# A change to a kernel

A Trainium2 kernel in raw Bass. Each change is traced through the code before it is run; then its result is given, and at the end why.

## The inputs

From the reference program:

~~~python
D_MODEL = 1024
BATCH = 1
SEQ = 512
DEPTH = 1
D_FF = 2816
D_PLE = 256
D_GMLP = D_MODEL
N_SGU_GROUPS = 4
CHUNK = 128
D_POOL = D_MODEL
POOL_WINDOWS = (2, 4, 8, 16)
N_POOL_GROUPS = len(POOL_WINDOWS)
D_IN = 2 * D_GMLP + D_POOL + 2 * D_MODEL
EPS = 1e-6
PLE_DIM = 256
D_MIX = D_MODEL
HEAD_DIM = 64
RMS_EPS = 1e-6
CONV_W = D_MIX // 4
CONV_K = 3
NSA_HEADS = 6
NSA_KV_HEADS = 2
NSA_GROUP = NSA_HEADS // NSA_KV_HEADS
NSA_W = NSA_HEADS * HEAD_DIM
NSA_KV_W = NSA_KV_HEADS * HEAD_DIM
CMP_BLOCK = 32
CMP_STRIDE = 16
SLC_BLOCK = 64
SLC_TOPK = 16
WIN = 512
Q_BLOCK = 128
FORCE_SCORE = 1e4
DIL_PAIRS = ((128, 1), (512, 4), (2048, 16))
DIL_HEADS_PER_PAIR = 2
DIL_HEADS = DIL_HEADS_PER_PAIR * len(DIL_PAIRS)
DIL_W = DIL_HEADS * HEAD_DIM
DIL_BLOCK = 128
IN_SIZES = ((CONV_W,) * 4
            + (NSA_W,) + (NSA_KV_W,) * 6
            + (NSA_HEADS * 3, NSA_W)
            + (DIL_W,) * 4)
D_IN_2 = sum(IN_SIZES)
_drawn_inputs = setup_inputs
def setup_inputs(seed=0):
    out = dict(first_inputs(seed))
    for name, value in second_inputs(seed + 1).items():
        if name != "x":
            out[name + "_2"] = value
    return out
def setup_inputs(seed=0):
    import zlib
    import numpy as np
    out = dict(_drawn_inputs(seed))
    spreads = {}
    factors = {'ffn1_pre_g': 4.346,
     'ffn1_post_g': 6.114,
     'mix_pre_g': 3.965,
     'sgu_norm_g': 23.774,
     'sgu_b': 8.0,
     'pool_scale': 6.094,
     'mix_post_g': 4.649,
     'ffn2_pre_g': 7.28,
     'ffn2_post_g': 8.0,
     'ple_pre_g': 8.0,
     'ple_post_g': 5.193,
     'norm_mix_2': 3.697,
     'conv_b_2': 34.098,
     'cmp_pe_2': 3.257,
     'p_2': 4.297,
     'w_ple_gate_2': 6.116,
     'w_ple_proj_2': 4.275}
    for name, (base, spread) in spreads.items():
        noise = np.random.default_rng([zlib.crc32(name.encode()), seed]).standard_normal(out[name].shape)
        drawn = base * np.exp(spread * noise) if base else spread * noise
        out[name] = __import__('jax').numpy.asarray(drawn.astype(out[name].dtype))
    for name, factor in factors.items():
        out[name] = (out[name] * factor).astype(out[name].dtype)
    return out
~~~

## The kernel

This version passes the check below. Parts that the changes do not touch are left out, as marked.

~~~python
from contextlib import ExitStack
import concourse.bass as bass
from concourse import mybir
F32 = mybir.dt.float32
F32R = mybir.dt.float32r
BF16 = mybir.dt.bfloat16
ALU = mybir.AluOpType
ACT = mybir.ActivationFunctionType
AX = mybir.AxisListType.X
T = 512
D = 1024
KD = D // 128
# ... lines 13 to 15 left out
SLOTS = 4
# ... lines 17 to 22 left out
        self.sem, self.at, self.n = sem, {}, 0
    def event(self, key, by=1):
        self.n += by
        self.at[key] = self.n
        return self.sem, by
class Idle:
    def then_inc(self, sem, by):
        return self
class Engine:
    def __init__(self, e):
        self.e, self.met = e, {}
    def wait_ge(self, signal, key):
# ... lines 35 to 42 stand in the diff
        return self.e.activation(*a, **kw) if self.e else Idle()
    def tensor_copy(self, *a):
        return self.e.tensor_copy(*a) if self.e else Idle()
    def tensor_tensor(self, *a):
        return self.e.tensor_tensor(*a) if self.e else Idle()
# ... lines 48 to 65 left out
    def dma_start(self, *a):
        return self.e.dma_start(*a) if self.e else Idle()
# ... lines 68 to 77 left out
def two_blocks(nc, A, out):
    ctx = ExitStack()
    with ctx:
        base, top = 16512, 229344
        place = {"at": base}
        def at(name, shape, dt, offset):
            return nc.alloc_sbuf_tensor_at(name, shape, dt, offset=offset)
# ... lines 85 to 93 left out
        h, _ = sb("h", [128, KD, T], F32)
        xh, _ = sb("xh", [128, KD, T], F32R)
        xl, _ = sb("xl", [128, KD, T], F32R)
        ah, ah_o = sb("ah", [128, KD, T], F32R)
        al, al_o = sb("al", [128, KD, T], F32R)
        bh, bh_o = sb("bh", [128, KD, T], F32R)
        bl, bl_o = sb("bl", [128, KD, T], F32R)
        f, f_o = sb("f", [128, KD, T], F32)
        raw, raw_o = sb("raw", [128, SLOTS, 1024], F32)
        wlo = at("wlo", [128, SLOTS, 1024], F32R, raw_o)
        whi, _ = sb("whi", [128, SLOTS, 1024], F32R)
        act_t, _ = sb("act_t", [128, 4, T], F32)
        tmp_t, _ = sb("tmp_t", [128, 4, T], F32)
        sq_t, sq_o = sb("sq_t", [128, 2, T], F32)
        rpre, _ = sb("rpre", [128, T], F32)
        rtok, _ = sb("rtok", [128, 4], F32)
        m_o = place["at"]
        place["at"] += 12 * 1024
        vnt, vnt_o = sb("vnt", [128, 4, 256], F32)
        ident, _ = sb("ident", [128, 128], F32)
        ones, _ = sb("ones", [128, 128], F32)
        cols, _ = sb("cols", [128, 96], F32)
        half, _ = sb("half", [128, 16], F32)
        mcaus, _ = sb("mcaus", [128, 4, 128], BF16)
        mband, _ = sb("mband", [128, 2, 128], BF16)
        md4, _ = sb("md4", [128, 4, 128], BF16)
        md16, _ = sb("md16", [128, 4, 128], BF16)
        mcmp, _ = sb("mcmp", [128, 4, 31], F32)
        eps, _ = sb("eps", [128, 1], F32)
        inv, _ = sb("inv", [128, 16], F32)
        gates, _ = sb("gates", [128, 4, 18], F32)
        mv, _ = sb("mv", [128, 4, 2], F32)
        bnst, _ = sb("bnst", [128, 4, 2, 6], F32)
        lnr, _ = sb("lnr", [128, 4], F32)
        rows, _ = sb("rows", [96, 128], F32)
        post, _ = sb("post", [128, 16], F32)
        poolw = at("poolw", [128, 4, 2, 256], F32, m_o)
        poolw_lo = at("poolw_lo", [128, 4, 512], F32R, m_o)
# ... lines 132 to 142 stand in the diff
        csum = at("csum", [128, 2, 528], F32, f_o + 8448)
        diff = at("diff", [128, KD, T], F32, bl_o)
        prow = at("prow", [128, 4, 256], F32, bh_o + 6 * 2048)
        qn = at("qn", [128, 3, T], F32, bh_o)
# ... lines 147 to 173 left out
        G = [ctx.enter_context(nc.psum_tensor(f"G{i}", [128, T], F32)) for i in range(4)]
        X = [ctx.enter_context(nc.psum_tensor(f"X{i}", [128, T], F32)) for i in range(4)]
# ... lines 176 to 179 left out
        tmps = [tmp_t[:, i, :] for i in range(4)]
        sqs = [sq_t[:, i, :] for i in range(2)]
        every = []
        def signal(name):
            every.append(Signal(ctx.enter_context(nc.semaphore(name))))
            return every[-1]
# ... lines 186 to 188 left out
        ws_in, sgub_in, poolw_in, p_in = signal("ws_in"), signal("sgub_in"), signal("poolw_in"), signal("p_in")
        w1_in, w2_in, pe_in, out_done = signal("w1_in"), signal("w2_in"), signal("pe_in"), signal("out_done")
        unit_read, acc_done, turned = signal("unit_read"), signal("acc_done"), signal("turned")
        sum_done, spread_done, prep_mm = signal("sum_done"), signal("spread_done"), signal("prep_mm")
        f_turned = signal("f_turned")
# ... lines 194 to 199 stand in the diff
        w_lo, x_lo, h_done, f_scaled = signal("w_lo"), signal("x_lo"), signal("h_done"), signal("f_scaled")
        r_done, diag_dve, rpre_done, mixed = signal("r_done"), signal("diag_dve"), signal("rpre_done"), signal("mixed")
        pt_dve, normed_dve = signal("pt_dve"), signal("normed_dve")
        scaled, h_summed = signal("scaled"), signal("h_summed")
        stored, nm_done, p_scaled = signal("stored"), signal("nm_done"), signal("p_scaled")
        const, gated_done, summed, pool_done = signal("const"), signal("gated_done"), signal("summed"), signal("pool_done")
        units = []
        plan = {}
        end_of = {}
        def add_units(group, pieces_of, nk, wid, ends):
            first = len(units)
            for k0 in range(0, nk, 2):
                units.append((pieces_of(k0, min(2, nk - k0)), min(2, nk - k0), wid))
            plan[group] = (first, nk, wid)
            end_of[len(units) - 1] = (group, ends)
        def plain(w, parts, row0=0):
            def pieces(k0, n):
                o, got = 0, []
                for c0, c1 in parts:
                    src = w[row0 + k0 * 128:row0 + (k0 + n) * 128, c0:c1].rearrange("(k p) c -> p k c", p=128)
                    got.append((0, 128, 0, n, o, c1 - c0, src))
# ... lines 221 to 235 stand in the diff
        ffn_units("ffn1", A["ffn1_w_gate"][0], A["ffn1_w_up"][0], A["ffn1_w_down"][0])
        win = A["w_in"][0]
        halves("v", win, KD, D)
# ... lines 239 to 283 left out
        def wout_pieces(c0):
            def part(p0, p1, k, r0):
                return (p0, p1, k, 1, 0, 512, wout2[r0:r0 + p1 - p0, c0:c0 + 512].rearrange("p (k c) -> p k c", k=1))
            def pieces(k0, n):
                got = []
                for i, k in enumerate(out2_k[k0:k0 + n]):
                    if 2 <= k < 5:
                        got += [part(64 * g, 64 * g + 64, i, 256 + 192 * g + 64 * (k - 2)) for g in range(2)]
                    else:
                        got.append(part(0, 128, i, k * 128))
                return got
# ... lines 295 to 297 left out
        for c in range(2):
            halves("pg2", A["w_ple_gate_2"][0], KD, 0, (c,))
            if c == 0:
                halves("pp2", A["w_ple_proj_2"][0], 2)
# ... lines 302 to 307 stand in the diff
            return whi[:, n % SLOTS, :], wlo[:, n % SLOTS, :]
        colat, r = {}, 0
        for name, n in COLS:
# ... lines 311 to 313 left out
            return cols[:, colat[name] + m:colat[name] + m + 1]
        def tiles_of(hi, lo, key, n=KD, first=0):
            return [(hi[:, first + k, :], lo[:, first + k, :], (key, k)) for k in range(n)]
# ... lines 317 to 326 stand in the diff
                ahead(first + u // 2)
                for ti in range(tiles):
                    if ti in pumps:
                        pump(background)
                    if hooks and (u, ti) in hooks:
                        hooks[u, ti]()
# ... lines 333 to 335 left out
        TURNS = [[DIL + 8 * r_ + p for p in turn] for r_ in range(3) for turn in ((0, 1), (2, 3), (4,), (5,), (6,), (7,))]
# ... lines 337 to 372 left out
        def ft(i, c):
            return ftok[:, i, c * 512:(c + 1) * 512]
        def part(k, half):
# ... lines 376 to 381 stand in the diff
        def tensor(pe):
            background = []
            g_free = [[] for _ in range(4)]
            def ready(signal, key, half):
                pe.wait_ge(signal, (*key, half) if key[0] in HALVED else key)
            def gemm(group, x, tiles, by_token=False, order=None, pumps=(), hooks=None, ks=None, head=False, tail=False, banks=G, by_k=False):
                first, nk, wid = plan[group]
                order = order or list(range(tiles))
# ... lines 390 to 455 left out
            def tail_hooks(st, u):
                return {(u, 3, "mid"): lambda: turn_f(st, 0)}
# ... lines 458 to 467 left out
            def total(st, j, sq, first=False, end=False):
                if first and st in x0_after:
                    pe.wait_ge(rooted, x0_after[st])
                for i in range(4):
                    t = pe.matmul(X[0][:, i:i + 1], sq(i), ones[:, 0:1], first and i == 0, end and i == 3)
                t.then_inc(*sum_done.event((st, j)))
# ... lines 474 to 495 left out
            def prepare():
# ... lines 497 to 511 left out
                for n, d in enumerate((4, 16)):
                    oh = scr[0:d, 1, n * 128:n * 128 + 128]
                    pe.wait_ge(const, ("onehot", n))
                    if n:
                        pe.wait_ge(scaled, "ws")
# ... lines 517 to 532 stand in the diff
            pe.wait_ge(const, "ident")
            fill(2)
            pe.wait_ge(g_in, "g")
            pe.transpose(X[2][:, 0:8], rows[0:8, :], ident[0:8, 0:8]).then_inc(*prep_mm.event("g"))
# ... lines 537 to 540 left out
            hooks = pre_hooks("s0")
# ... lines 542 to 546 left out
            for c in range(2):
                gemm(("v", c), XT["x1"], 4, by_token=True, head=c == 0,
                     hooks=head_hooks("p1", True, pre_hooks("s1")) if c == 0 else None)
# ... lines 550 to 611 left out
            def embed(p, load):
                for k in range(2):
                    pe.wait_ge(p_in, p)
# ... lines 615 to 621 stand in the diff
            ffn("ffn2", XT["x2"], "p3", head_hooks("p2", False, pre_hooks("s2")), (3,), head=True)
            drain(background)
            gemm(("pg", 0), XT["x3"], 4, by_token=True, head=True, hooks=head_hooks("p3", True, pre_hooks("s3")))
            g_free[:] = [[(activated, ("pg", 0, i))] for i in range(4)]
            gemm(("pg", 1), XT["x3"], 4, by_token=True)
            for i in range(4):
                for c in range(2):
                    n = plan["pp", c][0]
                    bank = G[(2 * i + c) % 4]
# ... lines 631 to 635 left out
                    for k in range(2):
                        hi, lo, key = PT["p"][k]
# ... lines 638 to 937 left out
        def scalar(act):
            background = []
            split = {"n": 0, "reach": 0}
            def split_hi():
# ... lines 942 to 947 stand in the diff
                if n == LAST[0]:
                    act.wait_ge(acc_done, (("out2", 1), OUT2_ORDER[1][-1]))
                act.activation(parts_of(n)[0][:, 0:size], raw[:, n % SLOTS, 0:size], ACT.Copy).then_inc(*w_hi.event(n))
            def ahead(n):
                while split["n"] <= min(n + split["reach"], len(units) - 1):
                    split_hi()
            def operand(x, k, src):
                hi, _, key = x[k]
                act.activation(hi, src, ACT.Copy).then_inc(*x_hi.event(key))
            def root_f(st, i, bias=None):
# ... lines 958 to 960 left out
                act.activation(rpost[:, i:i + 1], ss1[:, i:i + 1], ACT.Sqrt, bias=bias0[:, i:i + 1] if bias is None else bias,
                               scale=1.0 / D).then_inc(*rooted.event((st, i)))
            def square_f(st, c, i):
                n = 4 * c + i
                if n > 1:
                    act.wait_ge(squared, (st, (n - 2) // 4, (n - 2) % 4))
                act.activation(sqs[n % 2], ft(i, c), ACT.Square,
                               accum_out=(ss1 if c else ss0)[:, i:i + 1]).then_inc(*squared.event((st, c, i)))
# ... lines 969 to 1023 left out
            def start_hi(k):
                act.wait_ge(h_done, ("x0", k))
                act.wait_ge(scaled, "g")
                act.activation(xh[:, k, :], hs[k], ACT.Copy, scale=col("ffn1_pre_g", k)).then_inc(*x_hi.event(("x0", k)))
            def root(st, key):
                act.wait_ge(sum_done, (st, key))
                act.activation(rtok[:, :], X[0][:, 0:4], ACT.Sqrt, bias=eps[:, 0:1], scale=1.0 / D).then_inc(*rooted.event(st))
            def sqrt_soon():
# ... lines 1032 to 1060 stand in the diff
                    root_f(post, i)
                cross(post, pre, gain, head, factor)
            def split_half(n, kk):
                act.wait_ge(raw_in[n], n)
                act.activation(whi[:, n, kk * 512:(kk + 1) * 512], raw[:, n, kk * 512:(kk + 1) * 512],
                               ACT.Copy).then_inc(*w_hi.event(n if kk else (n, "half")))
# ... lines 1067 to 1440 left out
        def vector(dve):
            background = []
            split = {"n": 0, "reach": 0}
            def split_lo():
                n = split["n"]
# ... lines 1446 to 1451 stand in the diff
            def ahead(n):
                while split["n"] <= min(n + split["reach"], len(units) - 1):
                    split_lo()
            def operand(x, k, src):
                hi, lo, key = x[k]
                dve.wait_ge(x_hi, key)
                dve.tensor_tensor(lo, src, hi.bitcast(F32), ALU.subtract).then_inc(*x_lo.event(key))
            def operand_scaled(x, k, gain):
                hi, lo, key = x[k]
# ... lines 1461 to 1598 left out
            def prepare():
# ... lines 1600 to 1610 left out
                dve.tensor_copy(wst[:, :, :].rearrange("p g s -> p (g s)"), X[2][:, :]).then_inc(*scaled.event("ws"))
# ... lines 1612 to 1614 left out
                for n in range(2):
                    dve.wait_ge(prep_mm, ("onehot", n))
                    dve.tensor_scalar(scr[:, 0, 128 + n * 128:256 + n * 128], X[3 - n][:, n * 128:n * 128 + 128], -1.0, -NEG,
                                      ALU.add, ALU.mult).then_inc(*scaled.event(("md", n)))
# ... lines 1619 to 1632 stand in the diff
                            if g >= 2:
                                dve.wait_ge(gated_done, (name, g - 2, p))
                            elif name == "ffn2" and g == 1:
                                dve.wait_ge(x_lo, ("p", p))
                            dve.wait_ge(rpre_done, st)
                            dve.tensor_tensor(acts[slot], G[p][:, :], rpre[:, :], ALU.mult).then_inc(*scaled.event((name, g, p)))
# ... lines 1639 to 1649 stand in the diff
            def start_lo(k):
                operand_scaled(XT["x0"], k, "ffn1_pre_g")
            dve.wait_ge(prep_mm, "g")
            dve.tensor_copy(cols[:, 0:8], X[2][:, 0:8]).then_inc(*scaled.event("g"))
            dve.wait_ge(scaled, "g")
            def split_half(n, kk):
                dve.wait_ge(w_hi, n if kk else (n, "half"))
# ... lines 1657 to 1802 left out
                dve.tensor_copy(ft(i, c), G[i][:, :]).then_inc(*f_scaled.event(("wo", c, i)))
# ... lines 1804 to 1827 left out
                dve.tensor_copy(rpre[:, :], X[0][:, :]).then_inc(*rpre_done.event("s4"))
# ... lines 1829 to 2164 left out
        def gpsimd(pool):
            background = []
            def ahead(n):
                pass
# ... lines 2169 to 2178 left out
            def pieces(dst, src, sig, key):
                pool.dma_start(dst, src).then_inc(*sig.event(key, 16))
            def prepare():
# ... lines 2182 to 2188 stand in the diff
                                           compare_op=ALU.is_ge, fill=0.0, base=0)
                t.then_inc(*const.event("ws"))
                for t in range(15):
                    k = pool.memset(inv[:, t:t + 1], 1.0 / (t + 1))
                k.then_inc(*const.event("inv"))
# ... lines 2194 to 2211 left out
                for n, d in enumerate((4, 16)):
# ... lines 2213 to 2215 left out
                    pool.affine_select(out=oh, in_=oh, compare_op=ALU.not_equal, fill=1.0, base=0,
                                       pattern=[[0, 128 // d], [1, d]], channel_multiplier=-1).then_inc(*const.event(("onehot", n)))
                yield
                yield
                for n, md in enumerate((md4, md16)):
                    mt = scr[:, 0, 128 + n * 128:256 + n * 128]
                    pool.wait_ge(scaled, ("md", n))
                    for b in range(3):
# ... lines 2224 to 2239 stand in the diff
                               pattern=[[-1, 128]], channel_multiplier=1).then_inc(*const.event("ident"))
            pool.memset(ones[:, :], 1.0).then_inc(*const.event("ones"))
            pool.memset(eps[:, :], EPS).then_inc(*const.event("eps"))
# ... lines 2243 to 2253 left out
            for c in range(2):
                for m in range(4):
                    j = 4 * c + m
                    gi = j // 2
                    lo, src = 0, cpad[:, m, :]
# ... lines 2259 to 2261 left out
                    for n in range(gi + 1):
# ... lines 2263 to 2269 left out
                        src = dst
            for j in range(KD):
                pool.wait_ge(mixed, ("yb", j))
# ... lines 2273 to 2279 stand in the diff
            pool.wait_ge(h_done, ("x4", 7, 1))
            pool.wait_ge(sum_done, ("s4", "acc"))
            pool.memset(stat[:, :], 0.0).then_inc(*const.event("stat"))
            pool.memset(sq_t[:, :, :], 0.0)
            pool.memset(vcs[:, :], 0.0).then_inc(*const.event("zeros"))
# ... lines 2285 to 2298 left out
            for j in range(3):
# ... lines 2300 to 2302 left out
                pool.tensor_tensor(tmps[(0, 1, 3)[j]], acts[j], odil[:, j, :], ALU.mult).then_inc(*gated_done.event(("dz", j)))
            for k in (0, 1, 2, 3, 4, 5, 6, 7):
                pool.wait_ge(x_lo, ("o", k))
            pieces(prow[:, :, :], A["p_2"][0, 0].rearrange("(i p) c -> p i c", p=128), p_in, "p2")
            pieces(grow[:, :], A["norm_final_2"].rearrange("(a c) -> a c", a=1).partition_broadcast(128), gain_in, "gain")
        def sync(sp):
# ... lines 2309 to 2316 stand in the diff
            sp.dma_start(rows[0:8, :], A["ffn1_pre_g"][0].rearrange("(a c) -> a c", c=128)).then_inc(*g_in.event("g", 16))
            for n in range(4):
                sp.dma_start(xrow[:, :, n * 256:(n + 1) * 256],
                             A["x"][0].rearrange("(i p) c -> p i c", p=128)[:, :, n * 256:(n + 1) * 256]).then_inc(*x_in[n].event("x", 16))
                if n < 3:
# ... lines 2322 to 2330 stand in the diff
                            A[name][0].rearrange("(a c) -> a c", c=128)
                        sp.dma_start(rows[colat[name]:colat[name] + n, :], src).then_inc(*row_in.event("rows", 16))
            orow = out[0].rearrange("(i p) c -> p i c", p=128)
            for i in range(4):
                for c in ((1, 0) if i == 3 else (0, 1)):
                    sp.wait_ge(mixed if c else activated, ("out", i))
# ... lines 2337 to 2345 left out
        def _(e):
# ... lines 2347 to 2365 left out
def kernel(**inputs):
# ... lines 2367 to 2377 left out
    for i, (shape, dtype) in enumerate(_OUTS):
        dt = _mybir.dt.from_np(_np.dtype(dtype))
        outs.append(nc.dram_tensor(f"out_{i}_dram", shape, dt, kind="ExternalOutput").ap())
# ... lines 2381 to 2383 left out
~~~

## The check

Each version is built for the chip and then run in the instruction-level simulator with its race detector on. The run must end, and the outputs must be finite and agree with the reference within bounds. A version can fail by a data race, a semaphore race, a deadlock, NaN or inf, wrong values, a read of memory that it has not written, or a refusal by the build. The simulator fills memory that was never written with NaN and refuses most reads of bytes that still belong to an earlier tile.

## Change 1, to the kernel above

~~~diff
--- before.py
+++ after.py
@@ -35,8 +35,8 @@
         if self.e and self.met.get(signal, 0) < signal.at[key]:
             self.met[signal] = signal.at[key]
             self.e.wait_ge(signal.sem, signal.at[key])
-    def matmul(self, out, lhs, rhs, start, stop):
-        return self.e.matmul(out, lhs, rhs, start=start, stop=stop) if self.e else Idle()
+    def matmul(self, out, lhs, rhs, start, stop, onto=False):
+        return self.e.matmul(out, lhs, rhs, start=start, stop=stop, skip_group_check=onto) if self.e else Idle()
     def transpose(self, *a):
         return self.e.transpose(*a) if self.e else Idle()
     def activation(self, *a, **kw):
@@ -132,11 +132,21 @@
         poolw_hi = [at(f"poolw_hi{i}", [128, 2, 512], F32R, o) for i, o in enumerate((sq_o, vnt_o))]
         wst = at("wst", [128, 4, 128], F32, m_o + 8192)
         sgub = at("sgub", [128, 4, 128], F32, m_o + 10240)
-        scr = at("scr", [128, 2, T], F32, bl_o)
+        scr = at("scr", [128, 2, T], F32, m_o)
         gate1 = at("gate1", [128, 4, T], F32, ah_o)
         sqf = at("sqf", [128, 2, 4, 2, 256], F32, f_o)
         acc = sqf[:, :, :, :, :].rearrange("p h b a c -> p h b (a c)")
-        wsr = at("wsr", [128, 4, 128], F32, bh_o)
+        wsr = at("wsr", [128, 4, 128], F32, m_o + 4096)
+        mixh = at("mixh", [128, 3, 7, 256], F32R, ah_o)
+        mixl = at("mixl", [128, 3, 7, 256], F32R, ah_o + 21504)
+        mixr = at("mixr", [128, 4, 256], F32, ah_o + 43008)
+        near = at("near", [128, 2, 2, 1024], F32, ah_o + 47104)
+        near_lo = at("near_lo", [128, 2, 2, 1024], F32R, ah_o + 47104)
+        far = [at(f"far{i}", [128, 1024], F32, o) for i, o in enumerate((sq_o, vnt_o))]
+        far_lo = [at(f"far_lo{i}", [128, 1024], F32R, o) for i, o in enumerate((sq_o, vnt_o))]
+        pemb_hi = at("pemb_hi", [128, 2, T], F32R, m_o)
+        pemb_lo = at("pemb_lo", [128, 2, T], F32R, m_o + 4096)
+        prow1 = at("prow1", [128, 4, 256], F32, m_o + 8192)
         xrow = f[:, :, :].rearrange("p k t -> p (k t)").rearrange("p (i c) -> p i c", i=4)
         vtok = ftok = xrow
         cpad = at("cpad", [128, 4, 528], F32, f_o)
@@ -194,6 +204,7 @@
         sgu_done, pooled_done = signal("sgu_done"), signal("pooled_done")
         score_done, p_turned, o_done = signal("score_done"), signal("p_turned"), signal("o_done")
         cmp_done = signal("cmp_done")
+        down_in, w_summed = [signal(f"down_in{p}") for p in range(3)], signal("w_summed")
         w_hi, x_hi, squared, rooted = signal("w_hi"), signal("x_hi"), signal("squared"), signal("rooted")
         diag_act, activated, taken, exp_done = signal("diag_act"), signal("activated"), signal("taken"), signal("exp_done")
         pt_act, od_done, normed_act = signal("pt_act"), signal("od_done"), signal("normed_act")
@@ -221,15 +232,35 @@
                     o += c1 - c0
                 return got
             return pieces
+        PARTS = ((0, 3), (3, 6), (6, 9), (9, 11))
+        STEPS = (("P1", (0, 1)), ("P2", (0, 1)), ("P5", (0, 1)), ("P1", (2,)), ("P2", (2,)), ("P5", (2,)),
+                 ("P6", (0, 1)), ("P6", (2,)), ("P3", (0, 1)), ("P7", (0, 1)), ("P7", (2,)), ("P3", (2,)),
+                 ("P4", (0, 1)), ("P4", (2,)))
+        LEFT = {"P1": 0, "P2": 1, "P4": 2, "P5": 3, "P6": 4, "P7": 5, "P3": 6}
+        LEFT_OF = {"P1": "a", "P2": "b", "P4": "b", "P5": "s", "P6": "s", "P7": "s", "P3": "s"}
+        RIGHT = {"P1": (0, 0), "P5": (0, 0), "P6": (0, 0), "P4": (0, 0), "P7": (0, 512), "P2": (1, 0), "P3": (1, 512)}
+        SUM_OF = {"P5": "T1", "P6": "T2", "P7": "T3", "P4": "T4"}
+        ADDS_TO = {"P1": (0, 0, 1), "P2": (0, 0, 1), "P6": (0, 1, -1), "P3": (0, 1, 1), "P5": (1, 1, 1), "P7": (1, 1, -1),
+                   "P4": (1, 0, 1)}
+        IN_RING = ("P1", "P2", "P5", "P6")
+        made = {}
         def ffn_units(name, wg, wu, wd):
-            for hf, (g0, g1) in enumerate(((0, 6), (6, 11))):
+            for q, (g0, g1) in enumerate(PARTS):
                 for g in range(g0, g1):
                     c = g * 256
                     add_units((name, "gu", g), lambda k0, n, c=c: plain(wg, [(c, c + 256)])(k0, n) + [
                         (p0, p1, k, m, 256, w, src) for p0, p1, k, m, o, w, src in plain(wu, [(c, c + 256)])(k0, n)],
                         KD, 512, 3)
+                if q < 3:
+                    plan[name, "fast", q] = (len(units), None, 512)
+                    for product, pairs in STEPS:
+                        made[len(units)] = (name, q, product, pairs)
+                        if pairs == (2,):
+                            end_of[len(units)] = ((name, "fast", q, product), 1)
+                        units.append((None, len(pairs), 512))
+                    continue
                 for c in range(2):
-                    add_units((name, "dn", hf, c), plain(wd, [(c * 512, c * 512 + 512)], g0 * 256), 2 * (g1 - g0), 512, 3)
+                    add_units((name, "dn", c), plain(wd, [(c * 512, c * 512 + 512)], g0 * 256), 2 * (g1 - g0), 512, 3)
         def halves(name, w, nk, c0=0, cs=(0, 1)):
             for c in cs:
                 add_units((name, c), plain(w, [(c0 + c * 512, c0 + c * 512 + 512)]), nk, 512, 3)
@@ -302,6 +333,35 @@
         LAST = [plan["pp2", c][0] for c in range(2)]
         def read_of(n):
             return (w_lo, n) if n in LAST else (acc_done, end_of[n]) if n in end_of else (unit_read, n)
+        def in_raw(n):
+            return n not in made or made[n][2] in IN_RING
+        def down_block(p, product):
+            row, c = RIGHT[product]
+            return near[:, p, row, c:c + 512] if p < 2 else far[row][:, c:c + 512]
+        def down_source(n):
+            _, _, product, pairs = made[n]
+            row, c = RIGHT[product]
+            return near[:, 0:2, row, c:c + 512] if len(pairs) == 2 else far[row][:, c:c + 512]
+        def ring(tile, n):
+            two = len(made[n][3]) == 2
+            return tile[:, n % SLOTS, :].rearrange("p (a c) -> p a c", a=2) if two else tile[:, n % SLOTS, 0:512]
+        def down_lo(n):
+            _, _, product, pairs = made[n]
+            if product in IN_RING:
+                return ring(wlo, n)
+            row, c = RIGHT[product]
+            return near_lo[:, 0:2, row, c:c + 512] if len(pairs) == 2 else far_lo[row][:, c:c + 512]
+        def down_parts(n, j):
+            _, _, product, pairs = made[n]
+            row, c = RIGHT[product]
+            c0 = slice(j * 512, j * 512 + 512)
+            if product in IN_RING:
+                lo = wlo[:, n % SLOTS, c0]
+            else:
+                lo = near_lo[:, pairs[j], row, c:c + 512] if pairs[j] < 2 else far_lo[row][:, c:c + 512]
+            return whi[:, n % SLOTS, c0], lo
+        def unit_of(name, q, product, p):
+            return plan[name, "fast", q][0] + STEPS.index((product, (2,) if p == 2 else (0, 1)))
         def parts_of(n):
             if n in LAST:
                 return lhi[:, LAST.index(n), :], llo[:, LAST.index(n), :]
@@ -317,10 +377,8 @@
         XT = {s: tiles_of(xh, xl, s) for s in ("x0", "x1", "x2", "x3", "x4", "x5")}
         AT = {s: tiles_of(ah, al, s) for s in ("a", "y", "o")}
         BT = tiles_of(bh, bl, "b")
-        PT = {s: tiles_of(bh, bl, s, 2, 4) for s in ("p", "p2")}
-        HT = {(name, hf): tiles_of(ah, al, (name, hf)) + [(bh[:, k, :], bl[:, k, :], ((name, hf), 8 + k)) for k in range(4)]
-              for name in ("ffn1", "ffn2") for hf in range(2)}
-        GROUPS = ((0, 6), (6, 11))
+        PT = {"p": tiles_of(pemb_hi, pemb_lo, "p", 2), "p2": tiles_of(bh, bl, "p2", 2, 4)}
+        HT = {name: tiles_of(ah, al, name, 4) for name in ("ffn1", "ffn2")}
         def along(group, tiles, ahead, background=None, pumps=(), hooks=None, leave=0):
             first, nk, _ = plan[group]
             for u in range(0, nk - 2 * leave, 2):
@@ -376,6 +434,15 @@
             return hs[k][:, half * 256:(half + 1) * 256]
         def turned_f(k):
             return X[k // 2][:, (k % 2) * 256:(k % 2) * 256 + 256]
+        def freed(name, q, product, t):
+            first = q == 0 and product in ("P1", "P5", "P6", "P4")
+            return taken if first else f_scaled, (name, q, product, t)
+        def added_before(name, q, product, t):
+            if product in ("P2", "P3", "P7"):
+                return freed(name, q, {"P2": "P1", "P3": "P6", "P7": "P5"}[product], t)
+            return freed(name, q - 1, {"P1": "P2", "P6": "P3", "P5": "P7", "P4": "P4"}[product], t)
+        def added_last(name, c, i):
+            return freed(name, 2, (("P2", "P3"), ("P4", "P7"))[i // 2][c], i % 2)
         ss0, ss1, bias0, rpost = (post[:, 4 * n:4 * n + 4] for n in range(4))
         def kept(i, c):
             return (stored if i % 2 else taken, ("h", i, c))
@@ -517,16 +584,48 @@
                     pe.matmul(X[3 - n][:, n * 128:n * 128 + 128], oh, oh, True, True).then_inc(*prep_mm.event(("onehot", n)))
                 yield
             def ffn(name, x, post, hooks, pumps=(), head=False):
-                for hf, (g0, g1) in enumerate(GROUPS):
+                for q, (g0, g1) in enumerate(PARTS):
                     for g in range(g0, g1):
-                        gemm((name, "gu", g), x, 4, order=[0, 2, 1, 3], pumps=pumps if g else (),
+                        gemm((name, "gu", g), x, 4, order=[2, 0, 3, 1] if q and g == g0 else [0, 2, 1, 3], pumps=pumps if g else (),
                              hooks=hooks if g == 0 else None, head=head and g == 0, by_k=name == "ffn1" and g == 0)
                         g_free[:] = [[(scaled, (name, g, m))] for m in range(4)]
+                    if q < 3:
+                        fast(name, q)
+                        continue
                     for c in range(2):
-                        end = hf == 1 and c == 1
-                        gemm((name, "dn", hf, c), HT[name, hf], 4, by_token=True, tail=end,
-                             hooks=tail_hooks(post, 6) if end else None)
-                        g_free[:] = [[(taken if hf == 0 else f_scaled, (name, hf, c, i))] for i in range(4)]
+                        gemm((name, "dn", c), HT[name], 4, by_token=True, tail=c == 1, hooks=tail_hooks(post, 0) if c else None)
+                        g_free[:] = [[(f_scaled, (name, 1, c, i))] for i in range(4)]
+            def fast(name, q):
+                banks = {"P1": G[0:2], "P6": G[0:2], "P7": G[0:2], "P4": G[0:2], "P5": G[2:4], "P3": G[2:4], "P2": X[0:2]}
+                onto = {"P6": "P1", "P7": "P6", "P4": "P7", "P3": "P5"}
+                first = plan[name, "fast", q][0]
+                for step, (product, pairs) in enumerate(STEPS):
+                    n = first + step
+                    pe.wait_ge(w_lo, n)
+                    for j, p in enumerate(pairs):
+                        key = ((name, q), p, LEFT_OF[product])
+                        pe.wait_ge(x_hi, key)
+                        pe.wait_ge(x_lo, key)
+                        w = down_parts(n, j)
+                        for t in range(2):
+                            if p == 0 and product in onto:
+                                pe.wait_ge(*freed(name, q, onto[product], t))
+                            elif p == 0 and product == "P2":
+                                if q:
+                                    pe.wait_ge(*freed(name, q - 1, "P2", t))
+                            elif p == 0:
+                                for sem, v in g_free[t if product == "P1" else 2 + t]:
+                                    pe.wait_ge(sem, v)
+                            for wi, tile in ((0, mixh), (1, mixh), (0, mixl)):
+                                begin = p == 0 and product not in onto and wi == 0 and tile is mixh
+                                end = p == 2 and tile is mixl
+                                m = pe.matmul(banks[product][t][:, :], tile[:, p, LEFT[product], t * 128:(t + 1) * 128], w[wi],
+                                              begin, end, product in onto)
+                            if p == 2:
+                                m.then_inc(*acc_done.event(((name, "fast", q, product), t)))
+                            elif t and p == pairs[-1]:
+                                m.then_inc(*unit_read.event(n))
+                g_free[:] = [[freed(name, q, product, t)] for product in ("P4", "P3") for t in range(2)]
             def fill(n):
                 for _ in range(n):
                     pe.matmul(G[3][:, 0:128], ident[:, :], ident[:, :], True, True)
@@ -615,7 +714,7 @@
                     if k:
                         pe.wait_ge(scaled, (p, 0))
                     for i in range(4):
-                        t = pe.transpose(X[3][:, i * 128:(i + 1) * 128], prow[:, i, k * 128:(k + 1) * 128], ident[:, :])
+                        t = pe.transpose(X[3][:, i * 128:(i + 1) * 128], (prow1 if p == "p" else prow)[:, i, k * 128:(k + 1) * 128], ident[:, :])
                     t.then_inc(*prep_mm.event((p, k)))
                     yield
             background.append(embed("p", None))
@@ -942,6 +1041,16 @@
                 n = split["n"]
                 split["n"] += 1
                 size = units[n][1] * units[n][2]
+                if n in made:
+                    name, q, product, pairs = made[n]
+                    for p in pairs:
+                        if product in SUM_OF:
+                            act.wait_ge(w_summed, (name, q, SUM_OF[product], p))
+                        else:
+                            act.wait_ge(down_in[p], (name, q))
+                    act.wait_ge(*read_of(n - SLOTS))
+                    act.activation(ring(whi, n), down_source(n), ACT.Copy).then_inc(*w_hi.event(n))
+                    return
                 act.wait_ge(raw_in[n % SLOTS], n)
                 if n >= SLOTS:
                     act.wait_ge(*read_of(n - SLOTS))
@@ -1032,29 +1141,62 @@
                 act.wait_ge(const, "eps")
                 act.activation(lnr[:, 0:1], eps[:, 0:1], ACT.Sqrt)
             def ffn(name, post, pre, gain, head, hooks, pumps=(), first=0):
-                for hf, (g0, g1) in enumerate(GROUPS):
+                def left(q, g, piece):
+                    pair, s = g - PARTS[q][0], 2 * (g % 2)
+                    if piece == "a":
+                        act.wait_ge(gated_done, (name, g, 0))
+                        to, src = mixh[:, pair, 0, :], tmps[s][:, 0:256]
+                    elif piece == "b":
+                        act.wait_ge(gated_done, (name, g, 1))
+                        to, src = mixh[:, pair, 1:3, :].rearrange("p a t -> p (a t)"), tmps[s + 1]
+                    else:
+                        act.wait_ge(mixed, (name, g, "S4"))
+                        to, src = (v.rearrange("p a t -> p (a t)") for v in (mixh[:, pair, 3:7, :], mixr[:, :, :]))
+                    act.activation(to, src, ACT.Copy).then_inc(*x_hi.event(((name, q), pair, piece)))
+                def gather(q, product, bank):
+                    half, c, sign = ADDS_TO[product]
+                    for t in range(2):
+                        act.wait_ge(acc_done, ((name, "fast", q, product), t))
+                        act.activation(ft(t + 2 * half, c), bank[t][:, :], ACT.Copy,
+                                       scale=float(sign)).then_inc(*taken.event((name, q, product, t)))
+                for q, (g0, g1) in enumerate(PARTS):
                     for g in range(g0, g1):
                         if g or not first:
                             along((name, "gu", g), 4, ahead, background, pumps if g else (), hooks if g == 0 else None)
+                        if q < 3 and g == g1 - 1:
+                            ahead(plan[name, "fast", q][0])
                         for p in range(2):
                             s = acts[2 * (g % 2) + p]
                             act.wait_ge(scaled, (name, g, p))
                             act.activation(s, s, ACT.Silu).then_inc(*activated.event((name, g, p)))
+                        if q < 3:
+                            left(q, g, "a")
+                            left(q, g, "b")
+                            if g == g1 - 1:
+                                ahead(plan[name, "fast", q][0] + 1)
+                            left(q, g, "s")
+                            continue
                         for p in range(2):
                             act.wait_ge(gated_done, (name, g, p))
-                            operand(HT[name, hf], 2 * (g - g0) + p, tmps[2 * (g % 2) + p])
+                            operand(HT[name], 2 * (g - g0) + p, tmps[2 * (g % 2) + p])
+                    if q < 3:
+                        for step in range(len(STEPS)):
+                            ahead(plan[name, "fast", q][0] + step)
+                            if q == 0:
+                                for after, product, bank in ((4, "P1", G[0:2]), (6, "P5", G[2:4]), (8, "P6", G[0:2])):
+                                    if step == after:
+                                        gather(q, product, bank)
+                        if q == 0:
+                            gather(q, "P4", G[0:2])
+                        continue
                     for c in range(2):
-                        along((name, "dn", hf, c), 4, ahead, leave=hf * c)
-                        if hf and c:
+                        along((name, "dn", c), 4, ahead, leave=c)
+                        if c:
                             sqrt_soon()
                             break
                         for i in range(4):
-                            if hf == 0:
-                                act.wait_ge(acc_done, ((name, "dn", 0, c), i))
-                                act.activation(ft(i, c), G[i][:, :], ACT.Copy).then_inc(*taken.event((name, 0, c, i)))
-                            else:
-                                act.wait_ge(f_scaled, (name, 1, c, i))
-                                square_f(post, c, i)
+                            act.wait_ge(f_scaled, (name, 1, c, i))
+                            square_f(post, c, i)
                 def factor(i):
                     act.wait_ge(f_scaled, (name, 1, 1, i))
                     square_f(post, 1, i)
@@ -1446,6 +1588,14 @@
                 split["n"] += 1
                 size = units[n][1] * units[n][2]
                 dve.wait_ge(w_hi, n)
+                if n in made:
+                    name, q, product, pairs = made[n]
+                    if product == "P3":
+                        for p in pairs:
+                            dve.wait_ge(w_summed, (name, q, "T2", p))
+                            dve.wait_ge(w_summed, (name, q, "T3", p))
+                    dve.tensor_tensor(down_lo(n), down_source(n), ring(whi, n).bitcast(F32), ALU.subtract).then_inc(*w_lo.event(n))
+                    return
                 hi, lo = parts_of(n)
                 dve.tensor_tensor(lo[:, 0:size], raw[:, n % SLOTS, 0:size], hi[:, 0:size].bitcast(F32),
                                   ALU.subtract).then_inc(*w_lo.event(n))
@@ -1619,14 +1769,50 @@
                 yield
             def ffn(name, st, post, pre, gains, head, hooks, pumps=(), first=0):
                 def evict(c, i):
-                    dve.wait_ge(acc_done, ((name, "dn", 1, c), i))
-                    dve.wait_ge(taken, (name, 0, c, i))
+                    dve.wait_ge(acc_done, ((name, "dn", c), i))
+                    dve.wait_ge(*added_last(name, c, i))
                     dve.tensor_tensor(ft(i, c), G[i][:, :], ft(i, c), ALU.add).then_inc(*f_scaled.event((name, 1, c, i)))
-                for hf, (g0, g1) in enumerate(GROUPS):
+                def left_lo(q, g, piece):
+                    pair, s = g - PARTS[q][0], 2 * (g % 2)
+                    key = ((name, q), pair, piece)
+                    dve.wait_ge(x_hi, key)
+                    if piece == "a":
+                        to, src, hi = mixl[:, pair, 0, :], tmps[s][:, 0:256], mixh[:, pair, 0, :]
+                    elif piece == "b":
+                        to, hi = (v[:, pair, 1:3, :].rearrange("p a t -> p (a t)") for v in (mixl, mixh))
+                        src = tmps[s + 1]
+                    else:
+                        to, hi = (v[:, pair, 3:7, :].rearrange("p a t -> p (a t)") for v in (mixl, mixh))
+                        src = mixr[:, :, :].rearrange("p a t -> p (a t)")
+                    dve.tensor_tensor(to, src, hi.bitcast(F32), ALU.subtract).then_inc(*x_lo.event(key))
+                def left_sums(g):
+                    s = 2 * (g % 2)
+                    a11, a21 = tmps[s][:, 0:256], tmps[s][:, 256:512]
+                    a12, a22 = tmps[s + 1][:, 0:256], tmps[s + 1][:, 256:512]
+                    s1, s2, s3, s4 = (mixr[:, k, :] for k in range(4))
+                    dve.wait_ge(gated_done, (name, g, 0))
+                    dve.tensor_tensor(s3, a11, a21, ALU.subtract).then_inc(*mixed.event((name, g, "S3")))
+                    dve.wait_ge(gated_done, (name, g, 1))
+                    dve.tensor_tensor(s1, a21, a22, ALU.subtract).then_inc(*mixed.event((name, g, "S1")))
+                    dve.wait_ge(mixed, (name, g, "S1"))
+                    dve.tensor_tensor(s2, s1, a11, ALU.subtract).then_inc(*mixed.event((name, g, "S2")))
+                    dve.wait_ge(mixed, (name, g, "S2"))
+                    dve.tensor_tensor(s4, s2, a12, ALU.add).then_inc(*mixed.event((name, g, "S4")))
+                def gather(q, product, bank):
+                    half, c, sign = ADDS_TO[product]
+                    for t in range(2):
+                        to = ft(t + 2 * half, c)
+                        dve.wait_ge(acc_done, ((name, "fast", q, product), t))
+                        dve.wait_ge(*added_before(name, q, product, t))
+                        dve.tensor_tensor(to, to, bank[t][:, :],
+                                          ALU.add if sign > 0 else ALU.subtract).then_inc(*f_scaled.event((name, q, product, t)))
+                for q, (g0, g1) in enumerate(PARTS):
                     for g in range(g0, g1):
                         group = (name, "gu", g)
                         if g or not first:
                             along(group, 4, ahead, background, pumps if g else (), hooks if g == 0 else None)
+                        if q < 3 and g == g1 - 1:
+                            ahead(plan[name, "fast", q][0])
                         for p in range(2):
                             slot = 2 * (g % 2) + p
                             dve.wait_ge(acc_done, (group, p))
@@ -1639,11 +1825,29 @@
                             dve.wait_ge(acc_done, (group, 2 + p))
                             dve.tensor_tensor(tmps[slot], G[2 + p][:, :], rpre[:, :],
                                               ALU.mult).then_inc(*scaled.event((name, g, 2 + p)))
+                        if q < 3:
+                            left_lo(q, g, "a")
+                            left_sums(g)
+                            left_lo(q, g, "b")
+                            if g == g1 - 1:
+                                ahead(plan[name, "fast", q][0] + 1)
+                            left_lo(q, g, "s")
+                            continue
                         for p in range(2):
-                            operand(HT[name, hf], 2 * (g - g0) + p, tmps[2 * (g % 2) + p])
+                            operand(HT[name], 2 * (g - g0) + p, tmps[2 * (g % 2) + p])
+                    if q < 3:
+                        for step in range(len(STEPS)):
+                            ahead(plan[name, "fast", q][0] + step)
+                            for after, product, bank in ((4, "P1", G[0:2]), (5, "P2", X[0:2]), (6, "P5", G[2:4]),
+                                                         (8, "P6", G[0:2]), (11, "P7", G[0:2]), (12, "P3", G[2:4])):
+                                if step == after and (q or product in ("P2", "P7", "P3")):
+                                    gather(q, product, bank)
+                        if q:
+                            gather(q, "P4", G[0:2])
+                        continue
                     for c in range(2):
-                        along((name, "dn", hf, c), 4, ahead, leave=hf * c)
-                        if hf and c == 0:
+                        along((name, "dn", c), 4, ahead, leave=c)
+                        if c == 0:
                             for i in range(4):
                                 evict(0, i)
                 cross(post, pre, *gains, head, lambda i: evict(1, i))
@@ -2182,7 +2386,6 @@
                 pieces(wsr[:, :, :], A["sgu_w"][0].rearrange("g t s -> t g s"), ws_in, "ws")
                 pieces(sgub[:, :, :].rearrange("p g t -> p (g t)"),
                        A["sgu_b"].rearrange("a g t -> a (g t)").partition_broadcast(128), sgub_in, "sgub")
-                pieces(poolw[:, :, :, :], A["pool_w"][0].rearrange("g (k p) d -> p g k d", p=128), poolw_in, "poolw")
                 pool.wait_ge(ws_in, "ws")
                 for g in range(4):
                     t = pool.affine_select(out=wsr[:, g, :], in_=wsr[:, g, :], pattern=[[-1, 128]], channel_multiplier=1,
@@ -2224,16 +2427,36 @@
                         pool.tensor_copy(md[:, b, :], mt)
                     t = pool.affine_select(out=md[:, 3, :], in_=mt, pattern=[[-1, 128]], channel_multiplier=1, **keep)
                 t.then_inc(*const.event("masks"))
+                pool.wait_ge(const, "masks")
+                pool.wait_ge(prep_mm, "ws")
+                pieces(poolw[:, :, :, :], A["pool_w"][0].rearrange("g (k p) d -> p g k d", p=128), poolw_in, "poolw")
                 yield
             def ffn(name, pumps, hooks):
-                for hf, (g0, g1) in enumerate(GROUPS):
+                def total(q, into, p):
+                    to, by, read = {"T1": ("P1", "P7", "P1"), "T2": ("P1", "P3", "P5"), "T3": ("P7", "P3", None),
+                                    "T4": ("P1", "P2", "P6")}[into]
+                    pool.wait_ge(down_in[p], (name, q))
+                    if read:
+                        pool.wait_ge(w_lo, unit_of(name, q, read, p))
+                    else:
+                        pool.wait_ge(w_summed, (name, q, "T1", p))
+                    pool.tensor_tensor(down_block(p, to), down_block(p, to), down_block(p, by),
+                                       ALU.add).then_inc(*w_summed.event((name, q, into, p)))
+                for q, (g0, g1) in enumerate(PARTS):
                     for g in range(g0, g1):
                         along((name, "gu", g), 4, ahead, background, pumps if g else (), hooks if g == 0 else None)
+                        if q < 3 and g == g1 - 1:
+                            total(q, "T1", 0)
+                            total(q, "T1", 1)
                         for p in range(2):
                             slot = 2 * (g % 2) + p
                             pool.wait_ge(activated, (name, g, p))
                             pool.wait_ge(scaled, (name, g, 2 + p))
                             pool.tensor_tensor(tmps[slot], tmps[slot], acts[slot], ALU.mult).then_inc(*gated_done.event((name, g, p)))
+                    if q < 3:
+                        for into, p in (("T2", 0), ("T2", 1), ("T1", 2), ("T3", 0), ("T3", 1), ("T2", 2), ("T3", 2),
+                                        ("T4", 0), ("T4", 1), ("T4", 2)):
+                            total(q, into, p)
             pool.memset(ident[:, :], 0.0).then_inc(*const.event("blank"))
             pool.wait_ge(const, "blank")
             pool.affine_select(out=ident[:, :], in_=ident[:, :], compare_op=ALU.not_equal, fill=1.0, base=0,
@@ -2273,7 +2496,7 @@
                 pool.tensor_tensor(tmps[j % 4], tmps[j % 4], fs[j], ALU.add).then_inc(*gated_done.event(("y", j)))
             pool.wait_ge(x_lo, ("y", 7))
             pool.wait_ge(acc_done, (("ob", 1), 3))
-            pieces(prow[:, :, :], A["p"][0, 0].rearrange("(i p) c -> p i c", p=128), p_in, "p")
+            pieces(prow1[:, :, :], A["p"][0, 0].rearrange("(i p) c -> p i c", p=128), p_in, "p")
             gather_first("s2", "x2")
             ffn("ffn2", (), None)
             gather_first("s3", "x3")
@@ -2309,8 +2532,11 @@
             def send(j):
                 got, nk, wid = units[j]
                 s = j % SLOTS
-                if j >= SLOTS:
-                    sp.wait_ge(*read_of(j - SLOTS))
+                if got is None:
+                    return
+                held = [i for i in range(s, j, SLOTS) if in_raw(i)]
+                if held:
+                    sp.wait_ge(*read_of(held[-1]))
                 v = raw[:, s, 0:nk * wid].rearrange("p (k c) -> p k c", k=nk)
                 for p0, p1, k0, n, o, c, src in got:
                     sp.dma_start(v[p0:p1, k0:k0 + n, o:o + c], src).then_inc(*raw_in[s].event(j, 16))
@@ -2322,9 +2548,25 @@
                     send(n)
                 if n == 0:
                     sp.wait_ge(x_in[0], "x")
+            def send_down(name, q, row):
+                if q:
+                    sp.wait_ge(*read_of(plan[name, "fast", q - 1][0] + len(STEPS) - 1))
+                elif name == "ffn1":
+                    sp.wait_ge(squared, ("s0", 3))
+                else:
+                    sp.wait_ge(acc_done, (("wo", 1), 3))
+                    sp.wait_ge(squared, ("p2", 1, 3))
+                r0 = PARTS[q][0] * 256 + row * 128
+                p = row // 2
+                to = near[:, p, row % 2, :] if p < 2 else far[row % 2][:, :]
+                sp.dma_start(to, A[name + "_w_down"][0][r0:r0 + 128, :]).then_inc(*down_in[p].event((name, q), 16))
+            down_after = {plan[name, "gu", PARTS[q][0]][0] + 4 + row: (name, q, row)
+                          for name in ("ffn1", "ffn2") for q in range(3) for row in range(6)}
             sp.wait_ge(prep_mm, "g")
             for j in range(3, len(units)):
                 send(j)
+                if j in down_after:
+                    send_down(*down_after[j])
                 if j == 8:
                     for name, n in COLS:
                         src = A[name][0].rearrange("k (a c) -> (k a) c", c=128) if name == "conv_w_2" else \
~~~

### Trace

**Step 1. Hunks in order.**
- `Engine.matmul` gains `onto`, passed as `skip_group_check`.
- Layout: `scr` moves to m_o and `wsr` to m_o+4096. New tiles are `mixh`, `mixl`, `mixr`, `near` over ah..bl, `far` over `sq_t`/`vnt`, and `pemb_*`, `prow1` at m_o.
- Signals `down_in[3]` and `w_summed`.
- `ffn_units`: four PARTS, with 14 "made" units for q < 3 and a direct `dn` for q = 3.
- Helpers `in_raw`, `ring`, `down_parts`, `unit_of`, then `PT`, `HT`, `freed`, `added_before`, `added_last`.
- PE: `ffn` with order `[2, 0, 3, 1]` at the first g of q ≥ 1; `fast`, using G and X[0:2].
- `embed` reads `prow1`.
- ACT and DVE: made splits, left operands, gathers.
- GpSimd: later `poolw` DMA, `total`, `prow1` DMA.
- SP: `send` skips made units and waits on `held[-1]`; `send_down`.

**Step 2. Is the algebra right?** Left factors: P1 a11, P2 a12, P4 a22, P5 a21-a22, P6 a21-a22-a11, P7 a11-a21, P3 the P6 factor plus a12. Right factors: P1 b11, P2 b21, P5 b11+b12, P6 b11+b12+b22, P7 b12+b22, P3 b22, P4 the P6 factor plus b21.
- Bank G[0:2] holds P1, then +P6, +P7, +P4. Bank G[2:4] holds P5, then +P3.
- C12 = -(P1+P6) + (P5+P3) = a11b12+a12b22.
- C21 = P1+P6+P7+P4 = a21b11+a22b21.
- C22 = P5-(P1+P6+P7) = a21b12+a22b22.

All signs in `ADDS_TO` agree. Continuing with start False is sound because VectorE and ScalarE accesses leave the written-bits alone (the Trainium skill, PSUM).

**Step 3. Do the new tiles fit?** `mixh` covers 0..21504 from ah_o, `mixl` to 43008, `mixr` to 47104, `near` to 63488; the four tiles end at 65536. Each `far` is 4096 bytes, as are `sq_t` and `vnt`. `pemb_hi`, `pemb_lo` and `prow1` fill exactly 12288 bytes. `poolw` overlays `scr` and `wsr`, but its DMA now follows `pool.wait_ge(const, "masks")` and `pool.wait_ge(prep_mm, "ws")`. This closes for the printed users.

**Step 4. Are in-place weight sums ordered?** T1 overwrites b11 only after `w_lo` of P1, T2 after `w_lo` of P5, T4 after `w_lo` of P6. T3 overwrites b12, whose only raw reader is T1. P3's low part overwrites b22 after DVE waits for T2 and T3. P7 and P4 overwrite blocks with no later sum. Next-q DMAs wait for `read_of(... len(STEPS) - 1)`, the end of P4(2). `down_in[p]` receives two increments of 16 per q, and consumers wait for both. Closed.

**Step 5. Can the fast part deadlock?** Steps are 0 P1, 1 P2, 2 P5, 3 P1(2), 4 P2(2), 5 P5(2), 6-7 P6, 8 P3, 9-10 P7, 11 P3(2), 12-13 P4. In q = 0, ACT gathers P1 at loop step 4, and PE needs only step 3. PE step 6 waits for that gather. P5 is gathered after step 6 and PE step 8 needs it; P6 after step 8 and PE step 9 needs it. DVE gathers P7 after step 11, before PE step 12. GpSimd reaches T2(0), T2(1), T1(2), T3(0), T3(1) with nothing later than `w_lo` of step 3, so DVE's step 8 can run. At the last g, DVE issues `ahead(first)` before its gating work, so T1(0) has its `w_lo`. No cycle appears in the printed lines.

**Step 6. Left operands and f.** `mixr` is rewritten for the next g only after DVE waits `x_hi` for piece "s". `mixh` is rewritten in q+1 only behind `gated_done`, itself behind a `gu` product that PE ran after the previous fast part. `added_before` gives P1→P2, P6→P3, P5→P7 and last q→P4. `added_last` maps (i//2, c) to P2, P3, P4, P7, matching the last writer of each f block. Closed. X[0:2] for P2 at q = 0 is behind `rpre_done` and `scaled`, through P1's `g_free` waits.

**Step 7. Does the new tile order agree with the release of a weight slot?** `add_units(..., KD, 512, 3)` records `end_of` of a `gu` group's last unit as (group, 3). `read_of` turns this into a wait for `acc_done` at tile 3. With order `[0, 2, 1, 3]`, tile 3 is last and the wait covers the whole unit. The new order is `[2, 0, 3, 1] if q and g == g0`, used for g = 3, 6 and 9. Tile 1 comes after tile 3 there.

Could the `acc_done` keys be positions in the order rather than tile numbers? DVE waits `(group, p)` and reads `G[p]`, and under the new order position 0 is tile 2, so a positional key would let bank 0 be read too early. The keys are likely tile numbers. In g = 3 the increments come as tile 2, 0, 3, 1; waiting for key 3 means three of the four. The inner body of `gemm` is left out, but the order argument and these keys make this much likely.

**Step 8. Who uses that early release?** Let F be the first unit of g = 3. A `gu` group has 4 units, so its last is F+3. Unit F+7, last of g = 4, has the same slot.
- ACT writes `whi` for F+7 while going along g = 4. By then it has waited `scaled (name, 3, 1)`, which follows DVE's wait for G[1]. ACT and DVE are ordered.
- SP has no such wait. In `send(F+7)`, `held` contains F+3 and `held[-1]` is F+3, since `in_raw` holds for ordinary units. The only new wait is `acc_done` at key ("gu", 3), 3. Then `sp.dma_start(v[...], src)` writes `raw[:, s, ...]`.
- `wlo = at("wlo", ..., raw_o)` occupies the same bytes as `raw`. PE's tile 1 of unit F+3 still has to read the low parts in columns 128..255 of each k from that slot.

**Step 9. Does another SP wait cover tile 1?** Sends F+4..F+6 wait for `unit_read` of F..F+2, all before the last unit. `send_down` for q = 1 after F+4..F+6 waits for the end of P4(2) in q = 0, older still. Its call after F+7 comes too late. Nothing SP has met implies tile 1's completion. MATMULs complete in order (the Trainium skill, TensorE), but tile 1 is issued after tile 3, so that order gives no help. The DMA write and the PE read are unordered. The same pattern occurs at g = 6 and g = 9, and in ffn2.

**Step 10. Remaining place.** The tail hook's u becomes 0: q = 3 `dn` has nk = 4, so its last two units begin at 0, as 6 did for nk = 10. `along(..., leave=c)` agrees. The tail inside `gemm` is left out and is not judged.

**Step 11. Weighing.** The algebra, layout, sums and handshakes close. The single fault met is the changed tile order against the fixed `ends` of 3: SP may refill a raw slot while PE reads its low weights for tile 1. It first appears at g = 3 in ffn1. The missing order is present on every schedule, even if DMA latency hides the damage, so a race report is forecast ahead of any wrong value.

Verdict before the run: it fails with a data race (chance of passing: 14 in 100).

### Result

The version failed with a data race.

~~~text
RaceCondition: Single-core race (core 0)
WRITE(raw_57) without proper synchronization with prior op READ(wlo_58) which is PE instruction #559, but this WRITE is only synchronized with PE instructions through #557. The current op is SDMA packets on HWDGE queue of SP (qSPDynamicHW) engines 0,1,2,3,4,5,6,7,8,9,10,11,12,13,14,15 (#65 on engine 0).
Prior Instruction I-6722 :  PE Matmult out=[dt.float32@G1_set:[[512, 128], [1, 512]]] in=[dt.float32r@xh_50_set+3072:[[4096, 128], [1, 512]], dt.float32r@wlo_58_set+1152:[[4096, 128], [1, 128]]] start_tensor_calc=False stop_tensor_calc=False tile_size=(128, 128) tile_position=(0, 0) 
Current Instruction I-222 :  SP DMACopy wait:S[acc_done]>=29 out=[dt.float32@raw_57_set+1024:[[4096, 128], [512, 2], [1, 256]]] in=[dt.float32@in_ffn1_w_gate_dram_set+2163712:[[2816, 128], [360448, 2], [1, 256]]] queue=qSPDynamicHW mode=Copy oob_is_err=True cce_op=AluOpType.bypass single_packet=False ant_dge_precooked=True  update:S[raw_in1]+=16
~~~

## Trying a fix

Steps 7 to 9 found this. The awaited `S[acc_done]>=29` is 12 + 14 + 3: tile 3 of g = 3, third in order. PE #559 reads `wlo_58` at 1152, slot 1, tile 1. The repair must record tile 1 as `ends` for g = 3, 6, 9 in both ffns.

~~~diff
--- before.py
+++ after.py
@@ -251,5 +251,5 @@
                     add_units((name, "gu", g), lambda k0, n, c=c: plain(wg, [(c, c + 256)])(k0, n) + [
                         (p0, p1, k, m, 256, w, src) for p0, p1, k, m, o, w, src in plain(wu, [(c, c + 256)])(k0, n)],
-                        KD, 512, 3)
+                        KD, 512, 1 if q and g == g0 else 3)
                 if q < 3:
                     plan[name, "fast", q] = (len(units), None, 512)
~~~

With `ends` 1, `read_of` waits for the fourth increment, count 30 at g = 3, so SP and ACT refill the slot only after every tile. The order stays, and no memory is added. PE's tile 1 depends only on gathers that precede along g = 4, so the later wait closes no cycle. The risk is a second fault in the gathers, the overlays or left-out lines, which the early stop hid; the printed handshakes looked closed, so passing is favoured. Chance of passing: 77 in 100.

The patched version passed the check.

The run confirms that the later wait clears the race and exposes no second fault; the version was not run on a chip. The patch cures the fault and keeps the tile order. It gives up at most the overlap with tile 1 of the refill and of what SP issues behind it. "The repair must record tile 1" is too strong: an order ending in tile 3 would also do. "depends only on gathers" omits the waits for weights and operands.

## Why change 1 failed

The rule that decides is that a refill must follow the last read of its slot, so the tile named in `ends` has to be the last one in the order wherever, as for SP here, no other wait covers the tiles after it. It comes from the code and the message. Before the change, `order=[0, 2, 1, 3]` throughout made the fixed 3 true. A chip could be harmed too, since no wait orders the DMA against TensorE's last tile; whether the bytes change in time was not run.

The trace in hindsight. The forecast of a data race was right. Steps 7 to 9 decided it, and they hold. Step 7 inferred tile-number keys with the inner `gemm` left out; the wait value 29 agrees with that inference. The same fault that step 9 placed at g = 6, g = 9 and in ffn2 is removed by the same repaired expression. The patched version keeps the algebra, layout and handshakes of steps 2 to 6, so its passing settles those for the simulator only. Step 10 rests in part on the left-out tail code.

To carry over. When a change reorders the tiles of a matmul group, check every release keyed to a fixed "last" tile, and above all the DMA refill of the weight slot, which may have no other wait to cover the tile now last.
